# A change to a kernel

A Trainium2 kernel in raw Bass. Each change is traced through the code before it is run; then its result is given, and at the end why.

## The inputs

From the reference program:

~~~python
D_MODEL = 1024
BATCH = 1
SEQ = 1024
DEPTH = 1
DEC_BATCH = 1
DEC_SEQ = 1024
PAST_LEN = 128
N_HEADS_A = 8
HEAD_DIM_A = 64
DILATED_CONFIGS = ((128, 1), (512, 4), (2048, 16))
N_HEADS_B = 8
Q_LORA_RANK = 256
KV_LORA_RANK = 128
QK_NOPE_DIM = 64
QK_ROPE_DIM = 32
V_HEAD_DIM = 64
WIDTH_A = N_HEADS_A * HEAD_DIM_A
WIDTH_B = N_HEADS_B * V_HEAD_DIM
MIX_WIDTH = WIDTH_A + WIDTH_B
IN_PROJ_WIDTH = 3 * WIDTH_A + Q_LORA_RANK + KV_LORA_RANK + QK_ROPE_DIM
D_FF = 2816
CONV_WIDTH = 3
ROPE_THETA = 10000.0
EPS = 1e-6
Q_BLOCK = 128
NEG = -1e30
kernel_name = "hymba_dilated_mla_convffn_encoder"
_drawn_inputs = setup_inputs
def setup_inputs(seed: int = 0) -> dict:
    key = jax.random.key(seed)
    ks = jax.random.split(key, 20)
    f32 = jnp.float32
    def w(k, shape, fan_in):
        return jax.random.normal(k, shape, f32) * (fan_in ** -0.5)
    def gain(k, shape):
        return 1.0 + 0.1 * jax.random.normal(k, shape, f32)
    return {
        "x_prompt": jax.random.normal(ks[0], (BATCH, SEQ, D_MODEL), f32),
        "x_sample": jax.random.normal(ks[1], (DEC_BATCH, DEC_SEQ, D_MODEL), f32),
        "g_attn": gain(ks[2], (DEPTH, D_MODEL)),
        "w_in": w(ks[3], (DEPTH, D_MODEL, IN_PROJ_WIDTH), D_MODEL),
        "g_q_lora": gain(ks[4], (DEPTH, Q_LORA_RANK)),
        "w_uq": w(ks[5], (DEPTH, Q_LORA_RANK, N_HEADS_B * (QK_NOPE_DIM + QK_ROPE_DIM)), Q_LORA_RANK),
        "g_kv_lora": gain(ks[6], (DEPTH, KV_LORA_RANK)),
        "w_ukv": w(ks[7], (DEPTH, KV_LORA_RANK, N_HEADS_B * (QK_NOPE_DIM + V_HEAD_DIM)), KV_LORA_RANK),
        "g_out_a": gain(ks[8], (DEPTH, WIDTH_A)),
        "g_out_b": gain(ks[9], (DEPTH, WIDTH_B)),
        "w_o": w(ks[10], (DEPTH, MIX_WIDTH, D_MODEL), MIX_WIDTH),
        "g_ffn": gain(ks[11], (DEPTH, D_MODEL)),
        "w_up": w(ks[12], (DEPTH, D_MODEL, 2 * D_FF), D_MODEL),
        "w_conv": w(ks[13], (DEPTH, CONV_WIDTH, 2 * D_FF), CONV_WIDTH),
        "b_conv": 0.02 * jax.random.normal(ks[14], (DEPTH, 2 * D_FF), f32),
        "w_down": w(ks[15], (DEPTH, D_FF, D_MODEL), D_FF),
        "g_final": gain(ks[16], (D_MODEL,)),
    }
def setup_inputs(seed=0):
    import zlib
    import numpy as np
    out = dict(_drawn_inputs(seed))
    spreads = {}
    factors = {'b_conv': 5.052}
    for name, (base, spread) in spreads.items():
        noise = np.random.default_rng([zlib.crc32(name.encode()), seed]).standard_normal(out[name].shape)
        drawn = base * np.exp(spread * noise) if base else spread * noise
        out[name] = __import__('jax').numpy.asarray(drawn.astype(out[name].dtype))
    for name, factor in factors.items():
        out[name] = (out[name] * factor).astype(out[name].dtype)
    return out
~~~

## The kernel

This version passes the check below. Parts that the changes do not touch are left out, as marked.

~~~python
from contextlib import ExitStack
import concourse.bass as bass
from concourse import mybir
ALU = mybir.AluOpType
ACT = mybir.ActivationFunctionType
AXX = mybir.AxisListType.X
F32 = mybir.dt.float32
F32R = mybir.dt.float32r
BF16 = mybir.dt.bfloat16
P = 128
N_SEQ = 2
S = 1024
D = 1024
NT = S // P
NK = D // P
HEADS = 8
HA = 64
ROT = 32
HB = HA + ROT
WA = HEADS * HA
# ... lines 21 to 24 left out
COL = 256
# ... lines 26 to 30 left out
U_C, U_QK, U_V = 2, 4, 2
U_IN = U_C + U_QK + U_V
# ... lines 33 to 42 left out
ONE = 1
def encoder_kernel(nc: bass.Bass, x_seqs, g_attn, w_in, g_q, w_uq, g_kv, w_ukv, g_out, w_o, g_ffn,
                   w_up, conv_wb, w_down, g_final, ident, stack_ident, cos_a, sin_a, cos_b, sin_b,
                   log_count, out):
    with ExitStack() as ctx:
        used = set()
        def place(name, shape, dt, offset_kb):
            return nc.alloc_sbuf_tensor_at(name, shape, dt, offset=BASE + int(offset_kb * 1024))
# ... lines 51 to 53 left out
        R_O, R_C, R_Q, R_X, R_REST = 3.5, 35.5, 67.5, 131.5, 195.5
# ... lines 55 to 81 left out
        xt = [place(f"xt{i}", [P, D], F32, R_REST + 4 * i) for i in range(2)]
        at_hi = place("at_hi", [P, NK, S], F32R, R_X)
        at_lo = place("at_lo", [P, NK, S], F32R, R_X + 32)
        gin = place("gin", [P, D], F32, R_REST + 8)
# ... lines 86 to 97 left out
        logc = place("logc", [P, MASK_W], F32, R_Q + 56)
        st_a = dict(q=place("stqa", [P, NT, P], F32, R_REST), k=place("stka", [P, NT, P], F32, R_REST + 4),
                    v=place("stva", [P, NT, HA], F32, R_C + 29.75))
        ot_a = place("ot_a", [P, 2 * P], F32, R_C + 25)
        v2_a = [place(f"v2a{i}", [P, NT, P], F32R, R_Q + 48 + 4 * i) for i in range(2)]
        pr_a = [place(f"pr_a{i}", [P, S], F32, R_X + 56 + 4 * i) for i in range(2)]
        qh = [place(f"qh{i}", [P, S], F32R, R_Q + 32 + 16 * i) for i in range(2)]
        ql = [place(f"ql{i}", [P, S], F32R, R_Q + 36 + 16 * i) for i in range(2)]
        kh = [place(f"kh{i}", [P, S], F32R, R_Q + 40 + 16 * i) for i in range(2)]
        kl = [place(f"kl{i}", [P, S], F32R, R_Q + 44 + 16 * i) for i in range(2)]
        st_b = dict(q=place("stqb", [P, NT, HB], F32, R_REST), k=place("stkb", [P, NT, HB], F32, R_REST + 3),
                    v=place("stvb", [P, NT, HA], F32, R_REST + 6))
        ot_b = place("ot_b", [P, 2 * P], F32, R_C + 15)
        v2_b = [place(f"v2b{i}", [P, NT, P], F32R, R_C + 16 + 4 * i) for i in range(2)]
        pr_b = [place(f"pr_b{i}", [P, S], F32, R_C + 24 + 4 * i) for i in range(2)]
        qb = place("qb", [P, NT, HEADS * HB], F32, R_X)
        kb = place("kb", [P, NT, HEADS * HB], F32, R_X + 24)
        vb = place("vb", [P, NT, WA], F32, R_X + 48)
        NUQ, NUKV = HEADS * HB, HEADS * 2 * HA
        uq_hi = place("uq_hi", [P, 2, NUQ], F32R, R_Q)
        uq_lo = place("uq_lo", [P, 2, NUQ], F32R, R_Q + 6)
        ukv_hi = place("ukv_hi", [P, NUKV], F32R, R_Q + 12)
        ukv_lo = place("ukv_lo", [P, NUKV], F32R, R_Q + 16)
        uq_st = place("uq_st", [P, 2, NUQ], F32, R_Q + 20)
        ukv_st = place("ukv_st", [P, NUKV], F32, R_Q + 26)
        pba = [place(f"pba{i}", [P, HEADS, ROT], F32, R_Q + 30 + 2 * i) for i in range(2)]
        pbb = [place(f"pbb{i}", [P, HEADS, ROT], F32, R_Q + 31 + 2 * i) for i in range(2)]
        x1 = place("x1", [P, NT, D], F32, R_C)
        at2_hi = place("at2_hi", [P, NK, S], F32R, R_Q)
        at2_lo = place("at2_lo", [P, NK, S], F32R, R_Q + 32)
        wo_hi = [place(f"wo_hi{i}", [P, NK, COL], F32R, R_X + 32 + 16 * i) for i in range(2)]
        wo_lo = [place(f"wo_lo{i}", [P, NK, COL], F32R, R_X + 40 + 16 * i) for i in range(2)]
        wost = place("wost", [P, NK, COL], F32, R_REST)
# ... lines 131 to 143 left out
        gfin = place("gfin", [P, D], F32, R_O + 20)
        junk3 = place("junk3", [P, D], BF16, R_O + 24)
        pair = [ctx.enter_context(nc.psum_tensor(f"pair{i}", [P, 2 * 512], F32)) for i in range(4)]
# ... lines 147 to 152 left out
        s_ss, s_std, s_rs, s_xn = sem("squares_summed"), sem("rms_ready"), sem("rrms_ready"), sem("tile_normalised")
# ... lines 154 to 157 left out
        s_bw, s_bhi, s_blo = sem("b_weights_landed"), sem("b_weights_hi"), sem("b_weights_lo")
        s_bmm, s_bea, s_bed = sem("b_product_ready"), sem("b_evicted_by_act"), sem("b_evicted_by_dve")
# ... lines 160 to 164 left out
        s_mi, s_mihi, s_mid = sem("misc_bank_filled"), sem("misc_hi_split"), sem("misc_bank_free")
        s_vhi, s_vlo = sem("v_hi_split"), sem("v_lo_split")
        s_x1 = [sem(f"residual_landed{i}") for i in range(3)]
        s_og, s_gf2 = sem("output_gain_landed"), sem("mlp_gain_landed")
# ... lines 169 to 179 left out
        def await_(eng, semaphore, value):
            eng.wait_ge(semaphore, value)
            eng.sem_inc(s_passed, 1)
        def begin(eng, s, ph):
            eng.wait_ge(s_phase, s * (PHASES * ENGINES) + (ph * ENGINES + ONE))
# ... lines 185 to 188 left out
        FIRST = 7
# ... lines 190 to 201 left out
        def _(sp):
# ... lines 203 to 222 left out
            def load_first(row):
                sp.dma_start(xt[0][:], x_v[row]).then_inc(s_x[0], 16)
                sp.dma_start(gin[:], g_attn.partition_broadcast(P)).then_inc(s_gin, 16)
            def load_input_weights(row):
                sp.dma_start(wst[:], w_in_v[:, :, 3 * WA:3 * WA + RQ]).then_inc(s_wst, 16)
                sp.dma_start(xt[1][:], x_v[row + 1]).then_inc(s_x[1], 16)
# ... lines 229 to 236 left out
            with sp.Fori(0, N_SEQ) as s:
                await_(sp, s_out, s * (16 * NT) + ONE)
                sp.dma_start(glora[:, 0:RQ], g_q.partition_broadcast(P)).then_inc(s_inw, 16)
                sp.dma_start(glora[:, RQ:RC], g_kv.partition_broadcast(P)).then_inc(s_inw, 16)
                for t in range(2, NT):
                    await_(sp, s_tr, s * (3 * NT) + t - 1)
                    sp.dma_start(xt[t % 2][:], x_v[s * NT + t]).then_inc(s_x[t % 2], 16)
                    if t in (2, 4, 6):
                        u = t // 2
                        await_(sp, s_wlo, s * U_ALL + u)
                        if u == 1:
                            sp.dma_start(wst[:, :, 0:KV_COLS], w_in_v[:, :, 3 * WA + RQ:3 * WA + RC + ROT]).then_inc(s_wst, 16)
                        else:
                            sp.dma_start(wst[:], w_in_v[:, :, (u - 2) * COL:(u - 1) * COL]).then_inc(s_wst, 16)
                with sp.Fori(2, U_QK + U_V) as j:
                    await_(sp, s_wlo, s * U_ALL + j + U_C)
                    sp.dma_start(wst[:], w_in_v[:, :, bass.ds(j * COL, COL)]).then_inc(s_wst, 16)
                for i, n in enumerate("qkv"):
                    await_(sp, s_evd, s * EV_SEQ + (2 * (i + 1) if i < 2 else 2 * i + 1) * NT + EV_CREDIT)
# ... lines 256 to 259 left out
                def attention(mixer, src_q, src_k, src_v, dst, width):
                    n0 = s * (2 * HEADS) + mixer * HEADS
                    srcs = dict(q=(src_q, width), k=(src_k, width), v=(src_v, HA))
                    if mixer == 0:
                        await_(sp, s_mi, n0 * 8 + 4)
                    for n in "qk":
                        stage(1, srcs[n][0], dst, srcs[n][1], n)
                    if mixer == 0:
                        await_(sp, s_vlo, n0 + 1)
                    stage(1, srcs["v"][0], dst, srcs["v"][1], "v")
                    with sp.Fori(0, HEADS - 2) as h:
                        n = n0 + h
                        await_(sp, s_mi, n * 8 + (FIRST - 1))
                        stage(h + 2, srcs["q"][0], dst, srcs["q"][1], "q")
                        await_(sp, s_vlo, n + 2)
                        stage(h + 2, srcs["v"][0], dst, srcs["v"][1], "v")
                        await_(sp, s_mi, n * 8 + (FIRST + 1))
                        stage(h + 2, srcs["k"][0], dst, srcs["k"][1], "k")
                def heads_landed(mixer):
                    for n, k in (("q", 32), ("k", 32), ("v", 16)):
                        await_(sp, s_st[n], (s * (2 * HEADS) + (mixer + 1) * HEADS) * k)
# ... lines 281 to 291 left out
                for i in range(3):
                    sp.dma_start(x1[:, i, :], x_v[s * NT + i]).then_inc(s_x1[i], 16)
                sp.dma_start(gout[:], g_out.partition_broadcast(P)).then_inc(s_og, 16)
                attention(1, qb, kb, vb, st_b, HB)
                heads_landed(1)
                await_(sp, s_mi, (s * (2 * HEADS) + (2 * HEADS - 1)) * 8 + (FIRST - 3))
                await_(sp, s_vlo, s * (2 * HEADS) + 2 * HEADS)
                sp.dma_start(wost[:], w_o_v[:, :, 0:COL]).then_inc(s_wst, 16)
# ... lines 300 to 302 left out
                for i in range(3, NT):
                    sp.dma_start(x1[:, i, :], x_v[s * NT + i]).then_inc(s_x1[i % 3], 16)
                with sp.Fori(1, U_O) as j:
                    await_(sp, s_wlo, s * U_ALL + j + U_IN)
                    sp.dma_start(wost[:], w_o_v[:, :, bass.ds(j * COL, COL)]).then_inc(s_wst, 16)
                def slot_free(u):
                    await_(sp, s_ulo, s * (6 * NCH) + u - 2)
# ... lines 310 to 317 left out
                await_(sp, s_xn, s * (4 * NT) + 2 * NT)
# ... lines 319 to 326 left out
                sp.dma_start(gfin[:], g_final.partition_broadcast(P)).then_inc(s_gf, 16)
                with sp.Fori(0, NCH - 1) as c:
                    for k, what in enumerate(("u0", "d0", "d1", "u1", "u2", "u3")):
                        slot_free(c * 6 + 4 + k)
                        if what[0] == "u":
                            b = int(what[1])
                            load_up(b, c + 1, (4 + k) % 3)
                            await_(sp, s_cv, (s * NCH + c) * 4 + b + 1)
# ... lines 335 to 339 left out
                    slot_free(6 * NCH - 2 + f)
                    load_down(f, NCH - 1, (6 * NCH - 2 + f) % 3)
# ... lines 342 to 348 stand in the diff
            for t in range(2):
                sp.wait_ge(s_x[t], 16 * (N_SEQ * NT // 2 + 1))
# ... lines 351 to 354 left out
        def _(pe):
# ... lines 356 to 372 left out
            with pe.Fori(0, N_SEQ) as s:
                def c_transposed(tc):
                    pe.wait_ge(s_cn, s * NT + tc + 1)
                    if tc >= 1:
                        pe.wait_ge(s_clo, s * NT + tc)
                    for k in range(3):
# ... lines 379 to 385 stand in the diff
                    if t + 1 < NT:
                        pe.wait_ge(s_xn, s * (4 * NT) + t + 2)
                        transpose_tile(xt[(t + 1) % 2], pair[2])
# ... lines 389 to 396 left out
                with pe.Fori(0, (U_QK + U_V) // 2) as j:
                    for e in range(2):
                        pe.wait_ge(s_wlo, s * U_ALL + j * 2 + U_C + e + 1)
                        for t in range(NT):
                            if e == 0 and t == 0:
# ... lines 402 to 409 stand in the diff
                        for k in range(4):
                            tile = src[:, 4 * (r % 2) + k, 0:P] if src is st_a["q"] or src is st_a["k"] else src[:, 4 * (r % 2) + k, 0:HB]
                            rows = P if tile.shape[-1] == P else HB
                            tr = pe.transpose(bank(4 + i)[0:rows, k * P:(k + 1) * P], tile, idn[:])
                        tr.then_inc(s_mi, 1)
                c_transposed(NT - 1)
                pe.wait_ge(s_const, 16 * 3)
                for n in "qk":
                    pe.wait_ge(s_st[n], s * (2 * HEADS * 32) + 32)
                first_rounds(st_a["q"], st_a["k"])
                end(pe)
                def attention(mixer, prep_q, prep_k, score_passes, v2, ot, prob, st, pt_hi, pt_lo):
                    n0 = s * (2 * HEADS) + mixer * HEADS
# ... lines 423 to 428 left out
                    def round_(r, m, heads_staged):
                        pe.wait_ge(s_mid, m + ONE)
# ... lines 431 to 433 left out
                    def pv(e, n, g, half):
                        if half != 1:
# ... lines 436 to 438 left out
                            pe.wait_ge(s_ot, n * 4 + (g + ONE))
# ... lines 440 to 447 left out
                    def osum(n, g, m):
                        pe.wait_ge(s_ot, n * 4 + (g + 1 + ONE))
                        pe.wait_ge(s_mid, m + ONE)
                        for i in range(2):
                            mm = pe.matmul(bank(7)[:, i * HA:(i + 1) * HA], ot[:, i * P:(i + 1) * P], stk[:],
                                           start=True, stop=True)
                        mm.then_inc(s_mi, 1)
                    def step(e, n, t, left):
                        pe.wait_ge(s_pr, n * 8 + t + 1)
                        for hb in range(2):
                            pe.wait_ge(s_ptlo, n * 16 + 2 * t + hb - 1 + LO_CREDIT)
                            for k in range(4):
                                c = (4 * hb + k) * P
                                tr = pe.transpose(bank(4 + hb)[:, k * P:(k + 1) * P], prob[t % 2][:, c:c + P], idn[:])
                            tr.then_inc(s_pt, 1)
                        if t + 3 < NT or left:
# ... lines 464 to 466 left out
                        elif left:
                            if t + 3 == NT:
                                pe.wait_ge(s_mid, n * 8 + (FIRST + 1 + ONE))
                            scores(1 - e, t + 3 - NT)
                    def body(e, n, left):
                        for off, t, use, a, m in steps(n, left):
                            if left or not off:
# ... lines 474 to 480 stand in the diff
                            elif t < 2 and left:
                                pv(e, n, 3, t)
                            elif t < 2:
                                pv(e, n, 3, None)
                            elif left:
                                pv(1 - e, n + 1, 0, 0)
                    pe.wait_ge(s_mid, n0 * 8 + (3 + ONE))
                    scores(0, 0)
                    scores(0, 1)
                    pe.wait_ge(s_pr, n0 * 8 + 1)
                    scores(0, 2)
                    for t in range(3):
                        step(0, n0, t, HEADS - 1)
                        round_(t, n0 * 8 + 4 + t, n0 + 2)
                    pv(0, n0, 0, 0)
                    with pe.Fori(0, HEADS // 2 - 1) as j:
                        for e in range(2):
# ... lines 498 to 510 stand in the diff
                pe.wait_ge(s_blo, s * 2 + 2)
# ... lines 512 to 517 stand in the diff
                    for a, b in ((0, 512), (512, NUQ)):
                        passes = []
                        for k in range(2):
# ... lines 521 to 523 left out
                    mm.then_inc(s_bmm, 1)
                    for a, b in ((0, 512), (512, 1024)):
                        mm = product(pair[2 + t % 2][:, a:b], [
# ... lines 527 to 539 stand in the diff
                    passes = []
                    for k in range(NK):
                        passes += [(wu_hi[b][:, k, :], at2_hi[:, k, tok]), (wu_hi[b][:, k, :], at2_lo[:, k, tok]),
# ... lines 543 to 557 left out
                def mlp_input(t):
                    pe.wait_ge(s_xn, s * (4 * NT) + 2 * NT + t + 1)
# ... lines 560 to 562 left out
                def wo_input(t):
                    pe.wait_ge(s_xn, s * (4 * NT) + NT + t + 1)
                    if t == 1:
                        pe.wait_ge(s_mid, s * (16 * HEADS) + (16 * HEADS + ONE))
# ... lines 567 to 570 left out
                for u in range(U_O):
                    pe.wait_ge(s_wlo, s * U_ALL + U_IN + u + 1)
# ... lines 573 to 591 left out
                def down(c, tail):
# ... lines 593 to 596 left out
                    for t in range(NT):
                        if t == (PART // P if tail else 0):
                            pe.wait_ge(s_hlo, (s * NCH + c) * 2 + (2 + ONE))
# ... lines 600 to 622 left out
        def _(act):
            def squares(src, n_cols, junk_buf, col, done, j0=0):
                act.activation(junk_buf[:, j0:j0 + n_cols], src, ACT.Square, accum_out=ss[:, col:col + 1]).then_inc(done, 1)
            def rms(col, n, n_cols, done, inc=True):
                op = act.activation(sd[:, col:col + n], ss[:, col:col + n], ACT.Sqrt, bias=eps[:, 0:1], scale=1.0 / n_cols)
                if inc:
                    op.then_inc(done, 1)
            def act_hi(t, src, idx, at_hi):
                act.wait_ge(s_tr, idx + 1)
                act.copy(at_hi[:, :, t * P:(t + 1) * P], src[:].rearrange("p (k n) -> p k n", k=NK)).then_inc(s_ahi, 1)
# ... lines 633 to 657 stand in the diff
                             bank(6)[:, 0:3 * P].rearrange("p (k n) -> p k n", k=3)).then_inc(s_chi, 1)
                act_hi(0, pair[2], tb, at_hi)
                w_split(1, wst[:, :, 0:KV_COLS], wc_hi[1][:])
                act.wait_ge(s_out, s * (16 * NT) + ONE)
                for t in range(NT):
# ... lines 663 to 672 left out
                    act.copy(c[:, RQ:RC + ROT], bank((2 * t + 1) % 4)[:, 0:KV_COLS]).then_inc(s_eva, 1)
# ... lines 674 to 679 left out
                    if t in (3, 5):
                        w_split(t // 2 + 1, wst[:], w_hi[t // 2 - 1][:])
                    if t >= 1:
                        c_hi(t - 1)
                with act.Fori(0, U_QK // 2) as j:
                    for e in range(2):
                        act.wait_ge(s_mm, s * (U_ALL * NT) + j * (2 * NT) + (U_C + e + 1) * NT)
# ... lines 687 to 693 stand in the diff
                        act.activation(prob[t % 2][:], pair[t % 2][:], ACT.Exp, bias=nm[:, t % 4:t % 4 + 1],
                                       scale=scale, accum_out=den[:, e, t:t + 1]).then_inc(s_pr, 1)
                    def round_(r, m, e):
                        act.wait_ge(s_mi, m + 1)
                        (hi_q if r < 2 else hi_k)(e, r % 2)
                    def v_split(e, heads_staged):
                        act.wait_ge(s_st["v"], heads_staged * 16)
                        act.copy(v2[e][:, :, 0:HA], st["v"][:]).then_inc(s_vhi, 1)
                    def first_round(i, r):
                        act.wait_ge(s_mi, n0 * 8 + i + 1)
                        (hi_q if r < 2 else hi_k)(0, r % 2, bank(4 + i))
                    def evict(n, g):
                        act.wait_ge(s_pv, n * 4 + g + 1)
                        act.copy(ot[:], bank(6)[:, 0:2 * P]).then_inc(s_ot, 1)
                    def next_probs(e, n, t, left):
                        if t + 1 < NT:
                            prob_tile(e, n, t + 1)
                        elif left:
                            prob_tile(1 - e, n + 1, 0)
                    def step(n, t):
                        for hb in range(2):
                            act.wait_ge(s_pt, n * 16 + 2 * t + hb + 1)
                            act.copy(pt_hi[t // 2 % 2][:, 4 * hb:4 * hb + 4, t % 2 * P:(t % 2 + 1) * P],
                                     bank(4 + hb).rearrange("p (k n) -> p k n", k=4)).then_inc(s_pthi, 1)
                    def body(e, n, left):
                        for off, t, use, a, m in steps(n, left):
                            if left or not off:
                                next_probs((e + off) % 2, n + off, t, left - off)
                            if use == "osum":
                                evict(n, a)
                            if left or not off:
                                step(n + off, t)
                            if use == "round":
# ... lines 727 to 732 stand in the diff
                        first_round(i, r)
                    act.copy(v2[0][:, :, 0:HA], v_first).then_inc(s_vhi, 1)
                    prob_tile(0, n0, 0)
                    for t in range(3):
                        prob_tile(0, n0, t + 1)
                        step(n0, t)
                        round_(t, n0 * 8 + 4 + t, 1)
                    v_split(1, n0 + 2)
                    with act.Fori(0, HEADS // 2 - 1) as j:
                        for e in range(2):
                            body(e, j * 2 + (n0 + e), 2)
                    body(0, n0 + (HEADS - 2), 1)
                    body(1, n0 + (HEADS - 1), 0)
# ... lines 746 to 750 left out
                act.wait_ge(s_st["v"], s * (2 * HEADS * 16) + 16)
                def b_weights_hi():
                    act.wait_ge(s_bw, (s * 2 + 2) * 16)
# ... lines 754 to 760 stand in the diff
                    act.copy(qb[:, t, :].rearrange("p (h x) -> p h x", x=HB)[:, :, 0:HA],
                             pair[t % 2][:, 0:NUQ].rearrange("p (h x) -> p h x", x=HB)[:, :, 0:HA]).then_inc(s_bea, 1)
                    act.wait_ge(s_bmm, s * (2 * NT) + 2 * t + 2)
                    act.copy(kb[:, t, :].rearrange("p (h x) -> p h x", x=HB)[:, :, 0:HA],
                             pair[2 + t % 2][:].rearrange("p (h x) -> p h x", x=2 * HA)[:, :, 0:HA]).then_inc(s_bea, 1)
                end(act)
                def o_stats(t):
                    act.activation(junk2[:, 0:WA], o[:, t, 0:WA], ACT.Square, accum_out=ss[:, 2 * t:2 * t + 1])
                    act.activation(junk2[:, WA:D], o[:, t, WA:D], ACT.Square, accum_out=ss[:, 2 * t + 1:2 * t + 2]).then_inc(s_ss, 1)
# ... lines 770 to 779 stand in the diff
                    act_hi(t, pair[2 + t % 2], tb + NT + t, at2_hi)
                    if t + 2 < NT:
                        o_stats(t + 2)
                    if t == 3:
                        w_split(U_IN + 1, wost[:], wo_hi[1][:])
                for u in range(2, U_O):
                    act.wait_ge(s_mm, s * (U_ALL * NT) + (U_IN + u - 1) * NT)
                    w_split(U_IN + u, wost[:], wo_hi[u % 2][:])
# ... lines 788 to 791 left out
                    split(u3, slot, wu_hi[b][:].rearrange("p k n -> p (k n)"))
                for b in range(2):
# ... lines 794 to 800 stand in the diff
                    x1_stats(t, 2 * NT)
                    if t >= 3:
# ... lines 803 to 806 left out
                def conv(b, c):
# ... lines 808 to 811 left out
                    if b == 3:
                        act.wait_ge(s_hlo, (s * NCH + c) * 2 + (1 + ONE))
                    if b == 1:
                        act.wait_ge(s_hlo, (s * NCH + c) * 2 + ONE)
                    act.activation(dst[:], pair[b % 2][:], ACT.Identity, bias=cw[b][:, 3:4], scale=cw[b][:, 1:2]).then_inc(s_ci, 1)
                def conv_half(c, half):
                    K = (s * NCH + c) * 4 + 3
                    tok = slice(half * H, half * H + H)
                    if half == 0:
                        act.wait_ge(s_uph, s + 1)
                        act.wait_ge(s_cw[3], (s * NCH + c + 1) * 16)
                        act.wait_ge(s_hlo, (s * NCH + c) * 2 + (1 + ONE))
                    else:
                        act.wait_ge(s_up, K + 1)
                    act.activation(cv[:, tok], pair[1][:, tok], ACT.Identity, bias=cw[3][:, 3:4],
                                   scale=cw[3][:, 1:2]).then_inc(s_cih if half == 0 else s_ci, 1)
# ... lines 828 to 864 left out
                chunk(0, True, False)
                with act.Fori(1, NCH - 1) as c:
# ... lines 867 to 878 stand in the diff
            def normalise(dst, src, gain, col, idx, halves=1):
                dve.wait_ge(s_std, idx + 1)
                dve.reciprocal(rs[:, col:col + halves], sd[:, col:col + halves]).then_inc(s_rs, 1)
                dve.wait_ge(s_rs, idx + 1)
                w = D // halves
                for i in range(halves):
                    c = slice(i * w, (i + 1) * w)
                    op = dve.scalar_tensor_tensor(dst[:, c], src[:, c], rs[:, col + i:col + i + 1], gain[:, c], ALU.mult, ALU.mult)
                op.then_inc(s_xn, 1)
# ... lines 888 to 901 left out
            for s_free, n in ((s_ptlo, LO_CREDIT), (s_evd, EV_CREDIT), (s_ya, YA_CREDIT), (s_mid, ONE), (s_ot, ONE),
                              (s_hlo, ONE), (s_phase, ONE), (s_out, ONE)):
                for _ in range(n):
                    dve.sem_inc(s_free, 1)
# ... lines 906 to 918 stand in the diff
                tb = s * (3 * NT)
                def w_split(u, src, hi, lo):
                    unit_lo(s * U_ALL + u, src, hi, lo)
                def xnorm(t):
                    normalise(xt[t % 2][:], xt[t % 2][:], gin[:], 2 * t, xb + t)
# ... lines 924 to 929 left out
                w_split(1, wst[:, :, 0:KV_COLS], wc_hi[1][:], wc_lo[1][:])
                dve.wait_ge(s_inw, (s + 1) * 64)
                for t in range(NT):
# ... lines 933 to 943 left out
                    rotate(krot[:, t, :].unsqueeze(1), c[:, RC:RC + ROT].unsqueeze(1), cosb[:, t, :], sinb[:, t, :], 1, ROT,
                           pra[t % 2][:, 0:ROT].unsqueeze(1), prb[t % 2][:, 0:ROT].unsqueeze(1), s * ROT_SEQ + t, s_cn)
                    if t in (3, 5):
                        w_split(t // 2 + 1, wst[:], w_hi[t // 2 - 1][:], w_lo[t // 2 - 1][:])
                    if t >= 1:
                        c_lo(t - 1)
                heads4 = lambda a: a.rearrange("p (h x) -> p h x", x=HA)
                with dve.Fori(0, U_QK // 2) as j:
                    for e in range(2):
                        for t in range(NT):
                            dve.wait_ge(s_mm, s * (U_ALL * NT) + j * (2 * NT) + (U_C + e) * NT + t + 1)
                            rotate(heads4(qk[:, t, bass.ds(j * (2 * COL) + e * COL, COL)]), heads4(bank(t % 4)[:, 0:COL]),
                                   cosa[:, t, :], sina[:, t, :], COL // HA, HA, heads4(pra[t % 2][:]), heads4(prb[t % 2][:]),
                                   s * ROT_SEQ + j * (2 * NT) + (e + 1) * NT + t, s_evd)
                        w_split(j * 2 + 4 + e, wst[:], w_hi[e][:], w_lo[e][:])
                for u in range(U_V):
                    for t in range(NT):
                        dve.wait_ge(s_mm, s * (U_ALL * NT) + (U_C + U_QK + u) * NT + t + 1)
# ... lines 962 to 968 stand in the diff
                        sc = pair[t % 2][:]
                        if mixer == 0:
                            await_(dve, s_sc, idx + 1)
# ... lines 972 to 977 left out
                        dve.tensor_scalar(n, m, -scale, None, ALU.mult).then_inc(s_nm, 1)
                    def round_(r, e, idx):
                        dve.wait_ge(s_mihi, idx + 1)
                        (lo_q if r < 2 else lo_k)(e, r % 2)
                    def v_split(e, idx):
                        dve.wait_ge(s_vhi, idx + 1)
                        dve.tensor_tensor(v2[e][:, :, HA:P], st["v"][:], v2[e][:, :, 0:HA].bitcast(F32), ALU.subtract).then_inc(s_vlo, 1)
                    def sums(e, g):
                        dve.reciprocal(rden[:, g % 2 * 2:g % 2 * 2 + 2], den[:, e, 2 * g:2 * g + 2]).then_inc(s_rden, 1)
                    def osum(e, n, g, col, m):
                        r2 = slice(g % 2 * 2, g % 2 * 2 + 2)
                        dve.wait_ge(s_mi, m + 1)
                        dve.wait_ge(s_rden, n * 4 + g + 1)
                        dve.tensor_tensor(o[:, 2 * g:2 * g + 2, bass.ds(col, HA)],
                                          bank(7)[:, 0:2 * HA].rearrange("p (i x) -> p i x", i=2),
                                          rden[:, r2].unsqueeze(2).to_broadcast([P, 2, HA]), ALU.mult).then_inc(s_mid, 1)
                    def step(n, t):
                        for hb in range(2):
                            dve.wait_ge(s_pthi, n * 16 + 2 * t + hb + 1)
                            dst = (slice(None), slice(4 * hb, 4 * hb + 4), slice(t % 2 * P, (t % 2 + 1) * P))
                            dve.tensor_tensor(pt_lo[t // 2 % 2][dst], bank(4 + hb).rearrange("p (k n) -> p k n", k=4),
                                              pt_hi[t // 2 % 2][dst].bitcast(F32), ALU.subtract).then_inc(s_ptlo, 1)
                    def body(e, n, col, left):
                        for off, t, use, a, m in steps(n, left):
                            if use == "osum":
                                sums(e, a)
                            if left or not off:
                                step(n + off, t)
                                if t + 3 < NT or left - off:
                                    row_max((t + 3) % NT, (n + off) * 8 + t + 3)
                            if t == 5 and not left:
                                between()
                            if use == "round":
# ... lines 1011 to 1016 stand in the diff
                        dve.wait_ge(s_mihi, n0 * 4 + i + 1)
                        (lo_q if r < 2 else lo_k)(0, r % 2, bank(4 + i))
                    for i, r in enumerate(HEAD0[:3]):
                        first_round(i, r)
                    row_max(0, n0 * 8)
                    first_round(3, HEAD0[3])
                    row_max(1, n0 * 8 + 1)
                    dve.wait_ge(s_vhi, n0 + 1)
                    dve.tensor_tensor(v2[0][:, :, HA:P], v_first, v2[0][:, :, 0:HA].bitcast(F32), ALU.subtract).then_inc(s_vlo, 1)
                    row_max(2, n0 * 8 + 2)
                    for t in range(3):
                        step(n0, t)
                        row_max(t + 3, n0 * 8 + t + 3)
                        round_(t, 1, n0 * 4 + 4 + t)
                    v_split(1, n0 + 1)
                    with dve.Fori(0, HEADS // 2 - 1) as j:
                        for e in range(2):
                            body(e, j * 2 + (n0 + e), j * (2 * HA) + (mixer * WA + e * HA), 2)
                    body(0, n0 + (HEADS - 2), mixer * WA + (HEADS - 2) * HA, 1)
                    body(1, n0 + (HEADS - 1), mixer * WA + (HEADS - 1) * HA, 0)
                def lo_of(dst, hi, r0, r1):
                    def go(e, half, src=bank(7)):
                        c = slice(half * 512, half * 512 + 512)
                        dve.tensor_tensor(dst[e][r0:r1, c], src[r0:r1, :], hi[e][r0:r1, c].bitcast(F32),
                                          ALU.subtract).then_inc(s_mid, 1)
                    return go
                dve.wait_ge(s_logc, (s + 1) * 16)
                def b_weights_lo():
                    dve.wait_ge(s_bhi, s * 2 + 1)
                    dve.tensor_tensor(uq_lo[:], uq_st[:], uq_hi[:].bitcast(F32), ALU.subtract).then_inc(s_blo, 1)
# ... lines 1047 to 1053 stand in the diff
                    dve.wait_ge(s_bea, s * (2 * NT) + 2 * t + 1)
                    rotate(by_head(qb[:, t, :], HB)[:, :, HA:HB], by_head(pair[t % 2][:, 0:NUQ], HB)[:, :, HA:HB],
                           cosb[:, t, :], sinb[:, t, :], HEADS, ROT, pba[t % 2][:], pbb[t % 2][:],
                           s * ROT_SEQ + (1 + U_QK) * NT + t, s_bed)
                    dve.tensor_copy(by_head(kb[:, t, :], HB)[:, :, HA:HB], krot[:, t, :].unsqueeze(1).to_broadcast([P, HEADS, ROT]))
                    dve.wait_ge(s_bea, s * (2 * NT) + 2 * t + 2)
                    dve.tensor_copy(by_head(vb[:, t, :], HA), by_head(pair[2 + t % 2][:], 2 * HA)[:, :, HA:2 * HA]).then_inc(s_bed, 1)
                end(dve)
                def onorm(t):
# ... lines 1063 to 1072 stand in the diff
                    if u == 0:
                        dve.wait_ge(s_x1[t % 3], (s * len(range(t % 3, NT, 3)) + t // 3 + 1) * 16)
                    dve.wait_ge(s_mm, s * (U_ALL * NT) + (U_IN + u) * NT + t + 1)
                    col = slice(u * COL, (u + 1) * COL)
                    dve.tensor_tensor(x1[:, t, col], bank(t % 4)[:, 0:COL], x1[:, t, col], ALU.add).then_inc(s_evd, 1)
# ... lines 1078 to 1082 left out
                for t in range(NT):
                    act_lo(t, pair[2 + t % 2], tb + NT + t, at2_hi, at2_lo)
                    if t + 2 < NT:
                        onorm(t + 2)
                    if t >= 1:
                        add_unit(0, t - 1)
                    if t == 3:
                        w_split(U_IN + 1, wost[:], wo_hi[1][:], wo_lo[1][:])
                add_unit(0, NT - 1)
                w_split(U_IN + 2, wost[:], wo_hi[0][:], wo_lo[0][:])
# ... lines 1093 to 1128 left out
                def hidden_halves(c):
                    K = (s * NCH + c) * 4 + 3
                    i = (s * NCH + c) * 2 + 1
                    u, left, right = pair[1], cw[3][:, 0:1], cw[3][:, 2:3]
                    dve.wait_ge(s_cih, s + 1)
                    dve.scalar_tensor_tensor(cv[:, 1:H], u[:, 0:H - 1], left, cv[:, 1:H], ALU.mult, ALU.add).then_inc(s_th, 1)
# ... lines 1135 to 1142 left out
                    dve.scalar_tensor_tensor(cv[:, H:S], u[:, H - 1:S - 1], left, cv[:, H:S], ALU.mult, ALU.add).then_inc(s_c0, 1)
# ... lines 1144 to 1149 left out
                def add_down(t, c):
                    dve.wait_ge(s_dn, (s * NCH + c) * NT + t + 1)
                    dve.tensor_tensor(x1[:, t, :], pair[2 + t % 2][:], x1[:, t, :], ALU.add).then_inc(s_ya, 1)
# ... lines 1153 to 1176 left out
                for b in range(2, 4):
                    split_up(b, b, b % 3)
                chunk(0, True, False)
# ... lines 1180 to 1194 stand in the diff
    def rotary(width):
        half = width // 2
        inv = (np.float32(10000.0) ** (-np.arange(half, dtype=np.float32) * np.float32(2.0 / width))).astype(np.float32)
# ... lines 1198 to 1201 left out
    ca, sa = rotary(HA)
    cb, sb = rotary(ROT)
# ... lines 1204 to 1208 left out
    return dict(ident=eye, stack_ident=np.concatenate([np.eye(HA, dtype=np.float32)] * 2, 0),
# ... lines 1210 to 1235 left out
~~~

## The check

Each version is built for the chip and then run in the instruction-level simulator with its race detector on. The run must end, and the outputs must be finite and agree with the reference within bounds. A version can fail by a data race, a semaphore race, a deadlock, NaN or inf, wrong values, a read of memory that it has not written, or a refusal by the build. The simulator fills memory that was never written with NaN and refuses most reads of bytes that still belong to an earlier tile.

## Change 1, to the kernel above

~~~diff
--- before.py
+++ after.py
@@ -342,7 +342,7 @@
                 await_(sp, s_up, (s * NCH + NCH) * 4)
                 load_input_weights(s * (-NT) + NT)
                 for t in range(NT):
-                    await_(sp, s_xn, s * (4 * NT) + 3 * NT + t + 1)
+                    await_(sp, s_xn, s * (4 * NT) + 3 * NT + t + 2)
                     sp.dma_start(out_v[s * NT + t], x1[:, t, :]).then_inc(s_out, 16)
                 end(sp)
             sp.wait_ge(s_out, N_SEQ * 16 * NT + ONE)
@@ -379,7 +379,7 @@
                         tr = pe.transpose(bank(6)[:, k * P:(k + 1) * P], cr[tc % 2][:, k * P:(k + 1) * P], idn[:])
                     tr.then_inc(s_ctr, 1)
                 pe.wait_ge(s_ya, s * (NCH * NT) + YA_CREDIT)
-                pe.wait_ge(s_xn, s * (4 * NT) + 1)
+                pe.wait_ge(s_xn, s * (3 * NT) + 1)
                 transpose_tile(xt[0], pair[2])
                 for t in range(NT):
                     pe.wait_ge(s_alo, s * (3 * NT) + t + 1)
@@ -402,8 +402,10 @@
                                 pe.wait_ge(s_eva, s * (U_C * NT) + U_C * NT)
                             pe.wait_ge(s_evd, s * EV_SEQ + j * (2 * NT) + e * NT + t - 3 + EV_CREDIT)
                             unit(t, w_hi[e], w_lo[e], COL, bank(t % 4), at_hi, at_lo)
-                def first_rounds(src_q, src_k):
+                def first_rounds(src_q, src_k, ready=None):
                     for i, r in enumerate(HEAD0):
+                        if ready and i in (0, 2):
+                            pe.wait_ge(ready[0], ready[1 + i // 2])
                         src = src_q if r < 2 else src_k
                         if i == 2:
                             pe.wait_ge(s_clo, s * NT + NT)
@@ -474,7 +476,7 @@
                                 step((e + off) % 2, n + off, t, left - off)
                             if use == "round":
                                 round_(a, m, n + (2 if a == 3 else 3))
-                            if use == "osum":
+                            if use == "osum" and not (a == 3 and not left):
                                 osum(n, a, m)
                             if off == 0:
                                 pv(e, n, t // 2 - 1, t % 2)
@@ -498,13 +500,14 @@
                             body(e, j * 2 + (n0 + e), 2)
                     body(0, n0 + (HEADS - 2), 1)
                     body(1, n0 + (HEADS - 1), 0)
+                    return lambda: osum(n0 + (HEADS - 1), 3, n0 * 8 + (8 * HEADS - 1))
                 def prep(dst_rows, src):
                     def go(half):
                         for i in range(4):
                             tr = pe.transpose(bank(7)[0:dst_rows, i * P:(i + 1) * P], src[:, 4 * half + i, :], idn[:])
                         tr.then_inc(s_mi, 1)
                     return go
-                attention(0, prep(P, st_a["q"]), prep(P, st_a["k"]),
+                last_osum = attention(0, prep(P, st_a["q"]), prep(P, st_a["k"]),
                           lambda e, q, k: [(q2[e][:, q], khh[e][:, k]), (q2[e][:, q], kll[e][:, k])],
                           v2_a, ot_a, pr_a, st_a, pt_hi_a, pt_lo_a)
                 end(pe)
@@ -512,6 +515,7 @@
                 for t in range(NT):
                     tok = slice(t * P, (t + 1) * P)
                     if t == 1:
+                        last_osum()
                         pe.wait_ge(s_mid, s * (16 * HEADS) + (8 * HEADS + ONE))
                     if t >= 2:
                         pe.wait_ge(s_bed, s * (2 * NT) + 2 * (t - 2) + 2)
@@ -527,13 +531,13 @@
                             (ct_hi[:, 2, tok], ukv_hi[:, a:b]), (ct_hi[:, 2, tok], ukv_lo[:, a:b]),
                             (ct_lo[:, 2, tok], ukv_hi[:, a:b])])
                     mm.then_inc(s_bmm, 1)
-                pe.wait_ge(s_bed, s * (2 * NT) + 2 * NT)
-                first_rounds(qb, kb)
+                first_rounds(qb, kb, (s_bed, s * (2 * NT) + (2 * NT - 2), s * (2 * NT) + 2 * NT))
                 end(pe)
-                attention(1, prep(HB, st_b["q"]), prep(HB, st_b["k"]),
+                last_osum = attention(1, prep(HB, st_b["q"]), prep(HB, st_b["k"]),
                           lambda e, q, k: [(qh[e][0:HB, q], kh[e][0:HB, k]), (qh[e][0:HB, q], kl[e][0:HB, k]),
                                            (ql[e][0:HB, q], kh[e][0:HB, k])],
                           v2_b, ot_b, pr_b, st_b, pt_hi_b, pt_lo_b)
+                last_osum()
                 end(pe)
                 def up_half(b, half):
                     tok = slice(half * H, half * H + H)
@@ -633,25 +637,25 @@
             def load_table(func):
                 act.activation(warm[:], eps[:], func).then_inc(s_warm, 1)
             act.wait_ge(s_eps, 1)
-            def tile_stats(t, s):
+            def tile_stats(t, s, i):
                 act.wait_ge(s_x[t % 2], s * (16 * NT // 2) + 16 * (t // 2 + 1))
                 squares(xt[t % 2][:], D, junk, 2 * t, s_ss)
-                act.wait_ge(s_ss, s * (4 * NT) + t + 1)
+                act.wait_ge(s_ss, i + 1)
                 rms(2 * t, 1, D, s_std)
             def unit_hi(i, src, dst):
                 act.wait_ge(s_wst, (i + 1) * 16)
                 act.copy(dst, src).then_inc(s_whi, 1)
             load_table(ACT.Sqrt)
-            tile_stats(0, 0)
+            tile_stats(0, 0, 0)
             unit_hi(0, wst[:], wc_hi[0][:])
-            tile_stats(1, 0)
+            tile_stats(1, 0, 1)
             with act.Fori(0, N_SEQ) as s:
                 xb = s * (4 * NT)
                 tb = s * (3 * NT)
                 def w_split(u, src, dst):
                     unit_hi(s * U_ALL + u, src, dst)
                 def stats(t):
-                    tile_stats(t, s)
+                    tile_stats(t, s, xb + t)
                 def c_hi(tc):
                     act.wait_ge(s_ctr, s * NT + tc + 1)
                     act.copy(ct_hi[:, :, tc * P:(tc + 1) * P],
@@ -687,7 +691,7 @@
                         w_split(j * 2 + 4 + e, wst[:], w_hi[e][:])
                 c_hi(NT - 1)
                 end(act)
-                def attention(mixer, hi_q, hi_k, v2, ot, prob, st, scale, pt_hi, v_first, between):
+                def attention(mixer, hi_q, hi_k, v2, ot, prob, st, scale, pt_hi, v_first, between, near_end):
                     n0 = s * (2 * HEADS) + mixer * HEADS
                     def prob_tile(e, n, t):
                         act.wait_ge(s_nm, n * 8 + t + 1)
@@ -727,6 +731,8 @@
                                 round_(a, m, 1 - e if a == 3 else e)
                             if t == 5 and not left:
                                 between()
+                            if t == 0 and not left:
+                                near_end()
                             if off and t == 2 and left > 1:
                                 v_split(e, n + 3)
                     for i, r in enumerate(HEAD0):
@@ -754,7 +760,7 @@
                     act.copy(uq_hi[:], uq_st[:]).then_inc(s_bhi, 1)
                     act.copy(ukv_hi[:], ukv_st[:]).then_inc(s_bhi, 1)
                 attention(0, hi_of(q2, P), hi_of(khh, P), v2_a, ot_a, pr_a, st_a, SCALE_A, pt_hi_a, st_a["v"][:],
-                          b_weights_hi)
+                          b_weights_hi, lambda: None)
                 end(act)
                 for t in range(NT):
                     act.wait_ge(s_bmm, s * (2 * NT) + 2 * t + 1)
@@ -770,10 +776,11 @@
                     act.wait_ge(s_ss, xb + NT + t + 1)
                     rms(2 * t, 2, WA, s_std)
                 load_table(ACT.Exp)
+                def first_o_stats():
+                    act.wait_ge(s_mid, (s * (2 * HEADS) + (2 * HEADS - 1)) * 8 + (FIRST - 3 + 1 + ONE))
+                    o_stats(0)
                 attention(1, hi_of(qh, HB), hi_of(kh, HB), v2_b, ot_b, pr_b, st_b, SCALE_B, pt_hi_b, vb[:, :, 0:HA],
-                          lambda: w_split(U_IN, wost[:], wo_hi[0][:]))
-                act.wait_ge(s_mid, (s * (2 * HEADS) + (2 * HEADS - 1)) * 8 + (FIRST - 3 + 1 + ONE))
-                o_stats(0)
+                          lambda: w_split(U_IN, wost[:], wo_hi[0][:]), first_o_stats)
                 o_stats(1)
                 end(act)
                 for t in range(NT):
@@ -794,7 +801,7 @@
                     split_up(b, 0, 1, b)
                 def x1_stats(t, base):
                     squares(x1[:, t, :], D, junk2 if base == 2 * NT else junk3, 2 * t, s_ss)
-                    act.wait_ge(s_ss, xb + base + t + 1)
+                    act.wait_ge(s_ss, xb + (base + t + 1))
                     rms(2 * t, 1, D, s_std)
                 for t in range(NT):
                     act.wait_ge(s_evd, s * EV_SEQ + (U_ALL - U_C - 1) * NT + t + 1 + EV_CREDIT)
@@ -867,12 +874,12 @@
                     chunk(c, False, False)
                 chunk(NCH - 1, False, True)
                 load_table(ACT.Sqrt)
+                tile_stats(0, s + 1, xb + 3 * NT)
                 unit_hi((s + 1) * U_ALL, wst[:], wc_hi[0][:])
                 for t in range(NT):
                     act.wait_ge(s_ya, (s * NCH + NCH - 1) * NT + t + 1 + YA_CREDIT)
-                    x1_stats(t, 3 * NT)
-                for t in range(2):
-                    tile_stats(t, s + 1)
+                    x1_stats(t, 3 * NT + 1)
+                tile_stats(1, s + 1, xb + 4 * NT + 1)
                 end(act)
         @block.vector
         def _(dve):
@@ -906,13 +913,13 @@
             def unit_lo(i, src, hi, lo):
                 dve.wait_ge(s_whi, i + 1)
                 dve.tensor_tensor(lo, src, hi.bitcast(F32), ALU.subtract).then_inc(s_wlo, 1)
-            def first_tile(t, s):
+            def first_tile(t, s, i):
                 if t == 0:
                     dve.wait_ge(s_gin, (s + 1) * 16)
-                normalise(xt[t][:], xt[t][:], gin[:], 2 * t, s * (4 * NT) + t)
-            first_tile(0, 0)
+                normalise(xt[t][:], xt[t][:], gin[:], 2 * t, i)
+            first_tile(0, 0, 0)
             unit_lo(0, wst[:], wc_hi[0][:], wc_lo[0][:])
-            first_tile(1, 0)
+            first_tile(1, 0, 1)
             dve.wait_ge(s_const, 16 * 3)
             with dve.Fori(0, N_SEQ) as s:
                 xb = s * (4 * NT)
@@ -962,7 +969,7 @@
                         dve.tensor_copy(va[:, t, u * COL:(u + 1) * COL], bank(t % 4)[:, 0:COL]).then_inc(s_evd, 1)
                 c_lo(NT - 1)
                 end(dve)
-                def attention(mixer, lo_q, lo_k, v2, st, scale, pt_hi, pt_lo, v_first, between):
+                def attention(mixer, lo_q, lo_k, v2, st, scale, pt_hi, pt_lo, v_first, between, near_end):
                     n0 = s * (2 * HEADS) + mixer * HEADS
                     def row_max(t, idx):
                         m, n = mx[:, t % 4:t % 4 + 1], nm[:, t % 4:t % 4 + 1]
@@ -1011,6 +1018,8 @@
                                 round_(a, 1 - e if a == 3 else e, n * 4 + (7 if a == 3 else 8 + a))
                             if use == "osum":
                                 osum(e, n, a, col, m)
+                            if t == 0 and not left:
+                                near_end()
                             if off and t == 2 and left > 1:
                                 v_split(e, n + 2)
                     def first_round(i, r):
@@ -1047,7 +1056,7 @@
                     dve.wait_ge(s_bhi, s * 2 + 2)
                     dve.tensor_tensor(ukv_lo[:], ukv_st[:], ukv_hi[:].bitcast(F32), ALU.subtract).then_inc(s_blo, 1)
                 attention(0, lo_of(q2, q2, HA, P), lo_of(kll, khh, 0, P), v2_a, st_a, SCALE_A, pt_hi_a, pt_lo_a,
-                          st_a["v"][:], b_weights_lo)
+                          st_a["v"][:], b_weights_lo, lambda: None)
                 end(dve)
                 for t in range(NT):
                     by_head = lambda a, x: a.rearrange("p (h x) -> p h x", x=x)
@@ -1063,10 +1072,11 @@
                     if t >= 2:
                         dve.wait_ge(s_tr, tb + NT + t - 1)
                     normalise(xn[t % 2], o[:, t, :], gout, 2 * t, xb + NT + t, halves=2)
+                def first_onorm():
+                    dve.wait_ge(s_og, (s + 1) * 16)
+                    onorm(0)
                 attention(1, lo_of(ql, qh, 0, HB), lo_of(kl, kh, 0, HB), v2_b, st_b, SCALE_B, pt_hi_b, pt_lo_b,
-                          vb[:, :, 0:HA], lambda: w_split(U_IN, wost[:], wo_hi[0][:], wo_lo[0][:]))
-                dve.wait_ge(s_og, (s + 1) * 16)
-                onorm(0)
+                          vb[:, :, 0:HA], lambda: w_split(U_IN, wost[:], wo_hi[0][:], wo_lo[0][:]), first_onorm)
                 onorm(1)
                 end(dve)
                 def add_unit(u, t):
@@ -1180,15 +1190,15 @@
                 with dve.Fori(1, NCH - 1) as c:
                     chunk(c, False, False)
                 chunk(NCH - 1, False, True)
+                first_tile(0, s + 1, xb + 3 * NT)
                 dve.wait_ge(s_gf, (s + 1) * 16)
                 for t in range(NT):
                     add_down(t, NCH - 1)
                     if t >= 1:
-                        normalise(x1[:, t - 1, :], x1[:, t - 1, :], gfin, 2 * (t - 1), xb + 3 * NT + t - 1)
-                normalise(x1[:, NT - 1, :], x1[:, NT - 1, :], gfin, 2 * (NT - 1), xb + 4 * NT - 1)
-                first_tile(0, s + 1)
+                        normalise(x1[:, t - 1, :], x1[:, t - 1, :], gfin, 2 * (t - 1), xb + 3 * NT + t)
+                normalise(x1[:, NT - 1, :], x1[:, NT - 1, :], gfin, 2 * (NT - 1), xb + 4 * NT)
                 unit_lo((s + 1) * U_ALL, wst[:], wc_hi[0][:], wc_lo[0][:])
-                first_tile(1, s + 1)
+                first_tile(1, s + 1, xb + 4 * NT + 1)
                 end(dve)
 def tables():
     import numpy as np
~~~

### Trace

1. Hunks in order.
- SP output loop: the `s_xn` wait rises by one.
- PE loop top: the `s_xn` wait before `transpose_tile(xt[0], pair[2])` changes from `s * (4 * NT) + 1` to `s * (3 * NT) + 1`.
- PE `first_rounds`: optional `ready` waits at `i` 0 and 2.
- PE `body`: the last `osum` (`a == 3`, `left == 0`) is skipped and returned as a lambda. Mixer 0 issues it at `t == 1` of the B projection, mixer 1 right after attention.
- PE: the wait on `s_bed` at `2 * NT` is split into `2 * NT - 2` and `2 * NT`.
- ACT `tile_stats` and DVE `first_tile` take an explicit index `i`.
- ACT and DVE `near_end` at `t == 0 and not left`: `o_stats(0)` and `onorm(0)` move into the last head of mixer 1.
- ACT tail: `tile_stats(0, s + 1, xb + 3 * NT)` moves ahead of `x1_stats`, whose base becomes `3 * NT + 1`.
- DVE tail: `first_tile(0, s + 1, ...)` moves ahead of the final `normalise` calls, whose indices rise by one.

2. New count of `s_xn`, with NT = 8. The prologue gives 1 and 2. For s = 0, input tiles 2 to 7 give 3 to 8, `onorm` 9 to 16, the MLP input 17 to 24. The moved `first_tile(0, 1, 24)` gives 25, the final tiles 26 to 33, `first_tile(1, 1, 33)` gives 34. The total per sequence remains 32. For s = 1 the tail runs 57, then 58 to 65, then 66.

3. Does the PE's new wait name the right increment? For s = 0 it is 1; for s = 1 it is 24 + 1 = 25, the `first_tile(0, 1, 24)` of step 2. The formula fits only because N_SEQ = 2, which it is. The next wait, `s * (4 * NT) + t + 2` at t = 0, is 34, which is tile 1. `pair[2]` stays guarded by `pe.wait_ge(s_ya, s * (NCH * NT) + YA_CREDIT)`, unchanged. The SP wait is 26 + t for s = 0 and 58 + t up to 65 for s = 1, matching the final tiles. These waits are consistent.

4. `s_ss` and `s_std` follow the same order on ACT: `tile_stats(0, s + 1, 24)` waits for 25, `x1_stats(t, 25)` waits for 26 + t, `tile_stats(1, s + 1, 33)` waits for 34. DVE's `normalise` with idx `xb + 24 + t` for tile t − 1 waits on `s_std` at 25 + t, which is 26 for tile 0. The counts agree.

5. The move puts two statistics back to back in column 0. `tile_stats(0, s + 1, ...)` runs `rms(0, 1, D, s_std)`, which writes `sd[:, 0:1]` and raises `s_std` to 25. DVE reads it in `first_tile`: `dve.wait_ge(s_std, idx + 1)` then `dve.reciprocal(rs[:, 0:1], sd[:, 0:1])`. ACT next runs `x1_stats(0, 25)`, whose `rms(2 * t, 1, D, s_std)` at t = 0 writes `sd[:, 0:1]` again. Is the second write held until DVE's read is done?

6. ACT's waits between the two writes are `s_wst` in `unit_hi`, its own `s_ss`, and `act.wait_ge(s_ya, (s * NCH + NCH - 1) * NT + t + 1 + YA_CREDIT)`. The last is met by `add_down(0, NCH - 1)` on DVE, whose `.then_inc(s_ya, 1)` comes after `first_tile(0, s + 1, ...)`. Inside that `normalise`, `dve.wait_ge(s_rs, idx + 1)` blocks until the reciprocal has completed, and `add_down` is issued later. So the `s_ya` wait closes the `sd` hazard.

7. `rs[:, 0:1]` is read by `first_tile`'s `scalar_tensor_tensor` and rewritten by the reciprocal of final tile 0 on the same engine. The rewrite waits on `s_std` 26, which follows ACT's wait on `add_down(0)`; no wait names the earlier read's `s_xn` 25 directly. The Trainium skill, PSUM page, states that the VectorE queue is strict FIFO. This is a same-engine write after a read with two `add_down` between; the risk is modest. `ss[:, 0:1]` on ACT: read by `rms` (25), rewritten by `squares` after the `s_ya` chain, which depends on `s_std` 25. Ordered.

8. Earlier users of column 0 before `tile_stats(0, s + 1)` belong to the MLP input, many chunks back through `s_hlo` waits. `xt[0]` and `gin` are filled by `load_first`, whose call is left out, as is the placement of `junk`.

9. `near_end` fires when `t == 0 and not left`. In `body(1, n, 0)` the entries of `steps` with `off` set still pass through the loop: the PE body has `elif t < 2: pv(e, n, 3, None)` reached only with `off` nonzero. `steps` is left out. `pv(0, n0, 0, 0)` in the prologue together with `t // 2 - 1` suggests own steps 3 to 7 and then next-head steps 0 to 2, eight entries with `m = n * 8 + ...`. So `t == 0` occurs once, with off = 1, and `near_end` runs once.

10. Can `first_o_stats` deadlock there? It waits on `s_mid` at 120 + 4 + 1 + 1 = 126 for s = 0, that is 125 real increments: entry m = 124 done. Head 15's osums take m = 124 to 127. SP's use of `FIRST - 3` on `s_mi` and the PE's final `osum` at `n0 * 8 + 63` = 127 place the osums among the later entries. With entries ordered t = 3, 4, 5, 6, 7, 0, 1, 2, the t = 0 entry is the sixth, m near 125, so the awaited entry 124 lies before it. On ACT, `evict` of that entry comes before `near_end`. DVE's `onorm(0)` needs `s_std` 9 from the `rms` at line 771, the tail of `o_stats`, which ACT reaches without needing later DVE work. ACT's later `evict(n, 3)` waits only on PE. No cycle appears on this reading, which rests partly on `steps`.

11. `o_stats(1)` formerly followed the same wait, and tiles 0 and 1 share group g = 0, so the moved wait still covers it. `rms` uses Sqrt, and all `prob_tile` of the last head are skipped for `off` entries, so no Exp follows. `xn` and `junk2` placements are left out; `o_stats(0)` formerly ran without waiting for DVE's last osums, but `onorm(0)` now writes `xn[0]` earlier than PE's last `pv`, and any overlap cannot be checked.

12. Deferred osum for mixer 0. It writes `bank(7)`, in `pair[3]`; tile t = 0 uses `pair[0]` and `pair[2]`. At t = 1 `last_osum()` runs, then `pe.wait_ge(s_mid, ... 8 * HEADS + ONE)` holds the `pair[3]` writes until DVE has read bank 7. DVE's `osum` waits on `s_mi` 64, which needs only `s_blo`, `s_ot` and `s_mid` 64 beforehand, all earlier in DVE and ACT order. It reads `ot_a` at R_C + 25, now after `end(pe)`. Writers of R_C: `x1[:, 0:3]` covers R_C to R_C + 12; `pr_b[0]` covers R_C + 24 to 28 and overlaps, but it is written only after mixer 1 scores, downstream of `first_rounds`, which follow DVE's `s_bed` and thus its osum. `ct_hi` and `krot` are written earlier. SP lines 281 to 291 are left out.

13. The split `s_bed` wait. Two increments per tile: 14 means tiles 0 to 6 done. Rounds i = 0, 1 write banks 4 and 5, `pair[2]`, last read for tile 6 by DVE's `vb` copy (increment 14), itself after ACT's `s_bea` 14. Tile 7 uses `pair[1]` and `pair[3]`, covered by 16 at i = 2. If round 0 or 1 read tiles 4 to 7, tile 7 would be unready. `HEAD0` is left out; DVE's `row_max(0)` after three rounds needs q half 0 and both k halves, so q half 1 is last, and the order 0, 2, 3, 1 puts half 1 at i = 2 and 3. The `kb` rotary copy of tiles 0 to 3 has no increment of its own, but later DVE increments cover it.

14. Weighing. No printed line gives a certain fault: counts match, the column-0 reuse is closed by the `s_ya` wait, and banks 4 to 7 are guarded. The riskiest new accesses are `first_rounds` at `s_bed` 14 and the second `sd[:, 0:1]` write, closed by `pe.wait_ge(ready[0], ready[1 + i // 2])` and the `s_ya` wait. A data race remains possible at `rs` or `xn`. A pass is the forecast.

Verdict before the run: it passes the check (chance of passing: 62 in 100).

### Result

The version failed with a data race.

~~~text
RaceCondition: Single-core race (core 0)
WRITE(qh0_119) without proper synchronization with prior op READ(pba1_145) which is DVE instruction #713, but this WRITE is only synchronized with DVE instructions through #709.
Prior Instruction I-10505 : DVE TensorTensor wait:S[rotary_products]>=R[DVE_tmp_10502] out=[dt.float32@qb_135_set+5440:[[6144, 128], [96, 8], [1, 32]]] in=[dt.float32@pba1_145_set:[[256, 128], [1, 256]], dt.float32@pbb1_147_set:[[256, 128], [1, 256]]] op=AluOpType.add  update:S[b_evicted_by_dve]++1
Current Instruction I-7901 : ACT TensorCopy wait:S[misc_bank_filled]>=R[Activation_tmp_7898] out=[dt.float32r@qh0_119_set:[[1024, 96], [1, 512]]] in=[dt.float32@pair2_set:[[1024, 96], [1, 512]]]  update:S[misc_hi_split]++1
~~~

## Trying a fix

The message is an overlap in SBUF that step 13 did not weigh; it checked only the PSUM banks and the q and k tiles. `pba[1]` lies at `R_Q + 32` and `pbb[1]` at `R_Q + 33`, 1 KB each. `qh[0]` starts at `R_Q + 32`, and its first 512 columns cover both. DVE #713 is the last add of `rotate` at tile 7, which reads `pba[1]` and `pbb[1]` and raises `s_bed` to 15. The change lets PE start round 0 at 14. ACT then needs only `s_mi` to write `qh[0]`, so nothing orders it after #713. The old wait for 16 did. The repair has to make round 0 wait for increment 15; the vb copy behind 16 reads neither scratch tile. Moving the scratch would rest on left-out placements.

~~~diff
--- before.py
+++ after.py
@@ -532,5 +532,5 @@
                             (ct_lo[:, 2, tok], ukv_hi[:, a:b])])
                     mm.then_inc(s_bmm, 1)
-                first_rounds(qb, kb, (s_bed, s * (2 * NT) + (2 * NT - 2), s * (2 * NT) + 2 * NT))
+                first_rounds(qb, kb, (s_bed, s * (2 * NT) + (2 * NT - 1), s * (2 * NT) + 2 * NT))
                 end(pe)
                 last_osum = attention(1, prep(HB, st_b["q"]), prep(HB, st_b["k"]),
~~~

Count 15 is the increment of the reading add itself, so DVE, PE through `s_bed` and ACT through `s_mi` form the missing chain. Tile 7's rotation waits on nothing from `first_rounds`, so no cycle arises, and round 0 still precedes the vb copy. The patch brings no new access. The risk is a second fault hidden behind this one: left-out placements of `xn`, `junk2` and `junk` under the moved statistics and normalisations, or the reuse of column 0. Chance of passing: 70 in 100.

The patched version passed the check.

The run confirms that waiting for 15 removes the reported race and uncovers no other; the patched version was not run on a chip. The patch cures the fault. Round 0 gives up its overlap with tile 7's `rotate`, but may still run beside the vb copy. "The repair has to" is too strong: moving `pba` and `pbb` could keep 14. "round 0 still precedes the vb copy" is false: it may, unordered.

## Why change 1 failed

Rule, from the code's fixed SBUF offsets: when tensors share bytes, the last use of those bytes through the earlier one must be ordered before the first write of them through the next; across engines that takes a wait or a chain of waits. Before the change `pe.wait_ge(s_bed, s * (2 * NT) + 2 * NT)`, ahead of `first_rounds`, protected them.

The Trainium skill, "Trainium Architecture — The Big Picture", says engines synchronize only through semaphores, so a chip could corrupt tile 7's rotary `qb` columns, depending on timing (not run).

The trace in hindsight. Step 13 went wrong. It examined the weakened `s_bed` wait only for the banks and for the q and k tiles that the PE reads: "Tile 7 uses `pair[1]` and `pair[3]`, covered by 16 at i = 2." It never followed `s_mi` to ACT's `first_round` and its destination, which `hi_of(qh, HB)` names, nor listed the scratch that tile 7's `rotate` uses, `pba[t % 2]` and `pbb[t % 2]`. The placements of all three are printed. Step 14 then called this access closed by the `ready` wait, which is false for i = 0. Its opening claim, "No printed line gives a certain fault", is false for the same reason.

The semaphore counts of steps 2 to 4 recount correctly. The doubts about `rs` and `xn` were not the reported pair; those lines stand unchanged in the patched version, which settles nothing about the chip.

To carry over. When a wait is lowered in a kernel with hand-placed SBUF offsets, follow every instruction it now releases early, on all engines downstream, and compare the byte ranges they read or write with every buffer, scratch included, that the no longer awaited work still reads or writes. An overlap matters where at least one of the two accesses is a write and no other chain orders them.
